# Extra filler matmuls on the tensor engine at the start, before attention, and between layers

A Trainium2 kernel in raw Bass, reviewed for correctness before it was run.

## The reference

~~~python
import jax
import jax.numpy as jnp
from jax import lax
import numpy as np
D_MODEL = 1024
BATCH = 1
SEQ = 128
DEPTH = 2
DEC_BATCH = 1
DEC_SEQ = 1024
PAST_LEN = 128
GRID_W = 64
HEAD_DIM = 64
ATT_HEADS = 8
ATT_KV_HEADS = 2
ATT_GROUP = ATT_HEADS // ATT_KV_HEADS
ATT_WIDTH = ATT_HEADS * HEAD_DIM
KV_WIDTH = ATT_KV_HEADS * HEAD_DIM
M_HEADS = 4
M_DIM = 64
M_WIDTH = M_HEADS * M_DIM
G_GROUPS = 4
G_WIDTH = D_MODEL - ATT_WIDTH - M_WIDTH
CHUNK = 128
Q_BLOCK = 128
D_FF = 4 * D_MODEL
ROPE_BASE = 10000.0
EPS = 1e-6
DEEPNORM_ALPHA = (2 * DEPTH) ** 0.25
DEEPNORM_BETA = (8 * DEPTH) ** -0.25
PROJ_SIZES = (ATT_WIDTH, KV_WIDTH, KV_WIDTH, M_WIDTH, M_WIDTH, M_WIDTH, M_WIDTH, 4 * M_HEADS, G_WIDTH, G_WIDTH)
PROJ_WIDTH = ATT_WIDTH + 2 * KV_WIDTH + 4 * M_WIDTH + 4 * M_HEADS + 2 * G_WIDTH
kernel_name = "hybrid_diffusion_prefix_step"
def layer_norm(x, g, b):
    xf = x.astype(jnp.float32)
    mu = jnp.mean(xf, axis=-1, keepdims=True)
    var = jnp.mean(jnp.square(xf - mu), axis=-1, keepdims=True)
    y = (xf - mu) * lax.rsqrt(var + EPS) * g.astype(jnp.float32) + b.astype(jnp.float32)
    return y.astype(x.dtype)
def rms_norm(x, g):
    xf = x.astype(jnp.float32)
    y = xf * lax.rsqrt(jnp.mean(jnp.square(xf), axis=-1, keepdims=True) + EPS) * g.astype(jnp.float32)
    return y.astype(x.dtype)
def rope_1d(x, ang):
    cos = jnp.cos(ang)[None, :, None, :]
    sin = jnp.sin(ang)[None, :, None, :]
    xa, xb = jnp.split(x.astype(jnp.float32), 2, axis=-1)
    return jnp.concatenate([xa * cos - xb * sin, xa * sin + xb * cos], axis=-1).astype(x.dtype)
def axial_rope(x, rows):
    r, cidx = jnp.meshgrid(jnp.arange(rows, dtype=jnp.float32), jnp.arange(GRID_W, dtype=jnp.float32), indexing='ij')
    n_freq = HEAD_DIM // 4
    inv = ROPE_BASE ** (-jnp.arange(n_freq, dtype=jnp.float32) / n_freq)
    ang_r = r.reshape(-1)[:, None] * inv[None, :]
    ang_c = cidx.reshape(-1)[:, None] * inv[None, :]
    half = HEAD_DIM // 2
    return jnp.concatenate([rope_1d(x[..., :half], ang_r), rope_1d(x[..., half:], ang_c)], axis=-1)
def blocked_attention(q, k, v):
    B, T = q.shape[0], q.shape[1]
    nb = T // Q_BLOCK
    qb = q.reshape(B, nb, Q_BLOCK, ATT_KV_HEADS, ATT_GROUP, HEAD_DIM).transpose(1, 0, 2, 3, 4, 5)
    scale = HEAD_DIM ** -0.5
    def one_block(qblk):
        s = jnp.einsum('bqkgd,bskd->bkgqs', qblk, k).astype(jnp.float32) * scale
        p = jax.nn.softmax(s, axis=-1).astype(v.dtype)
        return jnp.einsum('bkgqs,bskd->bqkgd', p, v)
    o = lax.map(one_block, qb)
    return o.transpose(1, 0, 2, 3, 4, 5).reshape(B, T, ATT_WIDTH)
def mlstm_scan(q, k, v, ig, lf, state):
    B, T, H, D = q.shape
    nc = T // CHUNK
    to_c = lambda a: a.reshape(B, nc, CHUNK, H, D).transpose(1, 0, 3, 2, 4)
    to_cg = lambda a: a.reshape(B, nc, CHUNK, H).transpose(1, 0, 3, 2)
    mask = jnp.tril(jnp.ones((CHUNK, CHUNK), dtype=bool))
    def step(carry, inp):
        C, n, m = carry
        qc, kc, vc, ic, fc = inp
        b = jnp.cumsum(fc, axis=-1)
        logw = jnp.where(mask, b[..., :, None] - b[..., None, :] + ic[..., None, :], -jnp.inf)
        m_t = jnp.maximum(b + m[..., None], jnp.max(logw, axis=-1))
        w = jnp.exp(logw - m_t[..., None])
        s = jnp.einsum('bhtd,bhsd->bhts', qc, kc) * w
        inter = jnp.exp(b + m[..., None] - m_t)
        num = jnp.einsum('bhts,bhse->bhte', s, vc) + inter[..., None] * jnp.einsum('bhtd,bhde->bhte', qc, C)
        den = jnp.sum(s, axis=-1) + inter * jnp.einsum('bhtd,bhd->bht', qc, n)
        h = num / jnp.maximum(jnp.abs(den), jnp.exp(-m_t))[..., None]
        m_new = m_t[..., -1]
        decay = jnp.exp(b[..., -1] + m - m_new)
        wk = jnp.exp(b[..., -1:] - b + ic - m_new[..., None])
        C_new = decay[..., None, None] * C + jnp.einsum('bhs,bhsd,bhse->bhde', wk, kc, vc)
        n_new = decay[..., None] * n + jnp.einsum('bhs,bhsd->bhd', wk, kc)
        return (C_new, n_new, m_new), h
    state = tuple(s.astype(jnp.float32) for s in state)
    final, hs = lax.scan(step, state, (to_c(q), to_c(k), to_c(v), to_cg(ig), to_cg(lf)))
    return hs.transpose(1, 0, 3, 2, 4).reshape(B, T, H, D), final
def mlstm_bidir(q, k, v, o_pre, gates, state_f, state_b):
    B, T = q.shape[0], q.shape[1]
    flip = lambda a: jnp.flip(a, axis=1)
    h_f, st_f = mlstm_scan(q, k, v, gates[:, :, 0], jax.nn.log_sigmoid(gates[:, :, 1]), state_f)
    h_b, st_b = mlstm_scan(flip(q), flip(k), flip(v), flip(gates[:, :, 2]),
                           flip(jax.nn.log_sigmoid(gates[:, :, 3])), state_b)
    h = (h_f + flip(h_b)).reshape(B, T, M_WIDTH)
    return jax.nn.sigmoid(o_pre.astype(jnp.float32)) * h, st_f, st_b
def gmlp_spatial(u, v, ln_g, ln_b, ws, bs):
    B, T, _ = v.shape
    vn = layer_norm(v, ln_g, ln_b)
    vr = vn.reshape(B, T // CHUNK, CHUNK, G_GROUPS, G_WIDTH // G_GROUPS)
    s = jnp.einsum('gts,bcsgd->bctgd', ws, vr) + bs.T[None, None, :, :, None]
    return u * s.reshape(B, T, G_WIDTH)
def modulation(cv, w_mod, b_mod):
    return (jax.nn.silu(cv) @ w_mod + b_mod)[:, None, :]
def trunk_layer(x, mod, p, ctx=None):
    (w_in, q_g, k_g, gate_b, gln_g, gln_b, g_ws, g_bs, w_out, ln1_g, ln1_b, w_ff1, w_ff2, ln2_g, ln2_b) = p
    sh1, sc1, g1, sh2, sc2, g2 = jnp.split(mod, 6, axis=-1)
    B, T, _ = x.shape
    h = x * (1 + sc1) + sh1
    z = h @ w_in
    splits = np.cumsum(PROJ_SIZES)[:-1].tolist()
    qa, ka, va, qm, km, vm, om, gm, ug, vg = jnp.split(z, splits, axis=-1)
    qa = rms_norm(qa.reshape(B, T, ATT_HEADS, HEAD_DIM), q_g)
    ka = rms_norm(ka.reshape(B, T, ATT_KV_HEADS, HEAD_DIM), k_g)
    va = va.reshape(B, T, ATT_KV_HEADS, HEAD_DIM)
    qm = qm.reshape(B, T, M_HEADS, M_DIM).astype(jnp.float32)
    km = km.reshape(B, T, M_HEADS, M_DIM).astype(jnp.float32) * (M_DIM ** -0.5)
    vm = vm.reshape(B, T, M_HEADS, M_DIM).astype(jnp.float32)
    gates = gm.reshape(B, T, 4, M_HEADS).astype(jnp.float32) + gate_b.astype(jnp.float32)
    if ctx is None:
        q_att, k_all, v_all = qa, ka, va
        zero = (jnp.zeros((B, M_HEADS, M_DIM, M_DIM), jnp.float32),
                jnp.zeros((B, M_HEADS, M_DIM), jnp.float32),
                jnp.zeros((B, M_HEADS), jnp.float32))
        st_f, st_b = zero, zero
    else:
        k_c, v_c, st_f, st_b = ctx
        rows = T // GRID_W
        q_att = axial_rope(qa, rows)
        k_all = jnp.concatenate([k_c.astype(x.dtype), axial_rope(ka, rows)], axis=1)
        v_all = jnp.concatenate([v_c.astype(x.dtype), va], axis=1)
    att = blocked_attention(q_att, k_all, v_all)
    m_out, st_f_new, st_b_new = mlstm_bidir(qm, km, vm, om, gates, st_f, st_b)
    g_out = gmlp_spatial(ug, vg, gln_g, gln_b, g_ws, g_bs)
    y = jnp.concatenate([att, m_out.astype(x.dtype), g_out], axis=-1) @ w_out
    x = layer_norm(DEEPNORM_ALPHA * x + g1 * y, ln1_g, ln1_b)
    h2 = x * (1 + sc2) + sh2
    f = jnp.square(jax.nn.relu(h2 @ w_ff1)) @ w_ff2
    x = layer_norm(DEEPNORM_ALPHA * x + g2 * f, ln2_g, ln2_b)
    if ctx is None:
        return x, (ka, va, st_f_new, st_b_new)
    return x, None
def setup_inputs(seed: int = 0) -> dict:
    key = jax.random.key(seed)
    ks = jax.random.split(key, 32)
    nrm = lambda k, shape, s: jax.random.normal(k, shape, jnp.float32) * s
    D = D_MODEL
    gate_off = jnp.array([0.0, 3.0, 0.0, 3.0], jnp.float32)[None, :, None]
    return {
        "x_prompt": nrm(ks[0], (BATCH, SEQ, D), 1.0),
        "x_sample": nrm(ks[1], (DEC_BATCH, DEC_SEQ, D), 1.0),
        "c": nrm(ks[2], (DEC_BATCH, D), 1.0),
        "cache_attn_k": nrm(ks[3], (DEC_BATCH, DEPTH, PAST_LEN, ATT_KV_HEADS, HEAD_DIM), 1.0),
        "cache_attn_v": nrm(ks[4], (DEC_BATCH, DEPTH, PAST_LEN, ATT_KV_HEADS, HEAD_DIM), 1.0),
        "state_mlstm_C": nrm(ks[5], (DEC_BATCH, DEPTH, 2, M_HEADS, M_DIM, M_DIM), 0.1),
        "state_mlstm_n": nrm(ks[6], (DEC_BATCH, DEPTH, 2, M_HEADS, M_DIM), 0.1),
        "state_mlstm_m": nrm(ks[7], (DEC_BATCH, DEPTH, 2, M_HEADS), 0.5),
        "c_ctx": nrm(ks[8], (D,), 1.0),
        "w_mod": nrm(ks[9], (DEPTH, D, 6 * D), 0.5 * D ** -0.5),
        "b_mod": nrm(ks[10], (DEPTH, 6 * D), 0.1),
        "w_in": nrm(ks[11], (DEPTH, D, PROJ_WIDTH), D ** -0.5),
        "q_norm_g": 1.0 + nrm(ks[12], (DEPTH, HEAD_DIM), 0.1),
        "k_norm_g": 1.0 + nrm(ks[13], (DEPTH, HEAD_DIM), 0.1),
        "mlstm_gate_b": gate_off + nrm(ks[14], (DEPTH, 4, M_HEADS), 0.3),
        "gmlp_ln_g": 1.0 + nrm(ks[15], (DEPTH, G_WIDTH), 0.1),
        "gmlp_ln_b": nrm(ks[16], (DEPTH, G_WIDTH), 0.02),
        "gmlp_ws": nrm(ks[17], (DEPTH, G_GROUPS, CHUNK, CHUNK), CHUNK ** -0.5),
        "gmlp_bs": 1.0 + nrm(ks[18], (DEPTH, G_GROUPS, CHUNK), 0.1),
        "w_out": nrm(ks[19], (DEPTH, D, D), DEEPNORM_BETA * D ** -0.5),
        "ln1_g": 1.0 + nrm(ks[20], (DEPTH, D), 0.1),
        "ln1_b": nrm(ks[21], (DEPTH, D), 0.02),
        "w_ff1": nrm(ks[22], (DEPTH, D, D_FF), D ** -0.5),
        "w_ff2": nrm(ks[23], (DEPTH, D_FF, D), DEEPNORM_BETA * D_FF ** -0.5),
        "ln2_g": 1.0 + nrm(ks[24], (DEPTH, D), 0.1),
        "ln2_b": nrm(ks[25], (DEPTH, D), 0.02),
    }
def reference(x_prompt, x_sample, c, cache_attn_k, cache_attn_v, state_mlstm_C, state_mlstm_n, state_mlstm_m,
              c_ctx, w_mod, b_mod, w_in, q_norm_g, k_norm_g, mlstm_gate_b, gmlp_ln_g, gmlp_ln_b, gmlp_ws, gmlp_bs,
              w_out, ln1_g, ln1_b, w_ff1, w_ff2, ln2_g, ln2_b):
    xp, xs = x_prompt, x_sample
    ks_, vs_, Cs_, ns_, ms_ = [], [], [], [], []
    for l in range(DEPTH):
        p = (w_in[l], q_norm_g[l], k_norm_g[l], mlstm_gate_b[l], gmlp_ln_g[l], gmlp_ln_b[l], gmlp_ws[l],
             gmlp_bs[l], w_out[l], ln1_g[l], ln1_b[l], w_ff1[l], w_ff2[l], ln2_g[l], ln2_b[l])
        mod_ctx = modulation(c_ctx[None, :], w_mod[l], b_mod[l])
        xp, (k_l, v_l, sf, sb) = trunk_layer(xp, mod_ctx, p)
        ks_.append(k_l)
        vs_.append(v_l)
        Cs_.append(jnp.stack([sf[0], sb[0]], axis=1))
        ns_.append(jnp.stack([sf[1], sb[1]], axis=1))
        ms_.append(jnp.stack([sf[2], sb[2]], axis=1))
        mod_lat = modulation(c, w_mod[l], b_mod[l])
        ctx = (cache_attn_k[:, l], cache_attn_v[:, l],
               (state_mlstm_C[:, l, 0], state_mlstm_n[:, l, 0], state_mlstm_m[:, l, 0]),
               (state_mlstm_C[:, l, 1], state_mlstm_n[:, l, 1], state_mlstm_m[:, l, 1]))
        xs, _ = trunk_layer(xs, mod_lat, p, ctx)
    new_attn_k = jnp.stack(ks_, axis=1)
    new_attn_v = jnp.stack(vs_, axis=1)
    new_mlstm_C = jnp.stack(Cs_, axis=1)
    new_mlstm_n = jnp.stack(ns_, axis=1)
    new_mlstm_m = jnp.stack(ms_, axis=1)
    return (xp, xs, new_attn_k, new_attn_v, new_mlstm_C, new_mlstm_n, new_mlstm_m)
_drawn_inputs = setup_inputs
def setup_inputs(seed=0):
    import zlib
    import numpy as np
    out = dict(_drawn_inputs(seed))
    spreads = {}
    factors = {'cache_attn_k': 8.0,
     'cache_attn_v': 8.0,
     'state_mlstm_C': 8.0,
     'state_mlstm_n': 8.0,
     'state_mlstm_m': 8.0,
     'q_norm_g': 8.0,
     'gmlp_ln_g': 3.964,
     'gmlp_ln_b': 8.0,
     'gmlp_bs': 4.636}
    for name, (base, spread) in spreads.items():
        noise = np.random.default_rng([zlib.crc32(name.encode()), seed]).standard_normal(out[name].shape)
        drawn = base * np.exp(spread * noise) if base else spread * noise
        out[name] = jnp.asarray(drawn.astype(out[name].dtype))
    for name, factor in factors.items():
        out[name] = (out[name] * factor).astype(out[name].dtype)
    return out
~~~

## The kernel before

This version passed the check below.

Parts that the change does not touch are left out, as marked.

~~~python
from contextlib import ExitStack
import numpy as np
import concourse.bass as bass
from concourse import mybir
ALU = mybir.AluOpType
ACT = mybir.ActivationFunctionType
AX = mybir.AxisListType
F32 = mybir.dt.float32
F32R = mybir.dt.float32r
P = 128
D = 1024
KT = D // P
SEQ = 128
DEC_SEQ = 1024
NS = DEC_SEQ // P
NT = NS + 1
TOK = NT * P
GRP = 3 * P
NL = 2
HD = 64
HQ, HKV = 8, 2
HG = HQ // HKV
MH = 4
FF = 4 * D
HC = 4 * P
NFF = FF // HC
W = 512
EPS = 1e-6
M_SCALE = HD ** -0.5
ALPHA = (2 * NL) ** 0.25
NEG = -1e30
ZQM, ZKM, ZVM, ZOM, ZUG = 0, 256, 512, 768, 1024
ZW = 1280
ZQ, ZK, ZV = 0, 0, 128
SLOTS = 8
W0 = 256 + 4 * MH
G_IN, G_OUT, G_FF = 5, 2, 2 * NFF
GROUPS = G_IN + G_OUT + G_FF
RAW = 4
ROWS = 36
VE = HD + 1
PV = 2 * VE
NG = 2 * NT
N_E = 2 * (NS * NT + 1)
SCORES_AT = {1: 1, 3: 2, 6: 3}
PREP = ((0, 1), (), (2,), ())
PASSES = 6
FREED = (1, 1, 2, 2, 6, 6, 6, 5, 5)
N_P = 2 * NS * PASSES + 2
N_A = 2 * NS * 3
START = 8
NSLOT = 11
NCH = 4
CHUNKS = NL * 3 * NCH
HALVES = ((0, 1, 2, 3), (6, 7, 8, 9), (4, 5, 10, 11))
Z_CHUNKS = {0: (0, 1, 2), 1: (3, 4), 2: (5, 6, 7)}
M_ROWS = 3 * NCH
TURNED_CHUNKS = range(G_IN + G_OUT + 2, G_IN + G_OUT + 2 + 3 * NCH, 2)
FF_CHUNKS = 2
# ... lines 60 to 76 left out
RING = ring_order()
AT = {e: i for i, e in enumerate(RING)}
C_ID, C_MF, C_MB, C_BM, C_SEL, C_SELP = 0, 128, 256, 384, 514, 514 + 8
NCONST = C_SELP + 4 * 128
# ... lines 81 to 90 left out
FIRST_ORDER = ((0, 0), (1, 0), (0, 1), (1, 1), (0, 2), (1, 2)) + tuple((m, g) for m in (2, 3) for g in range(3))
# ... lines 92 to 126 left out
def build(nc, x_in, cond, w_mod, m_slots, b_mod, b_cols, w_slots, consts, rope, cache_k, cache_v, state0, row_in,
          qk_g, gln, ws_t, bs_t, ln_gb, ln_cols, y_out, k_out, v_out, c_out, n_out, m_out):
    zq_dram = nc.dram_tensor("zq_dram", (NT, P, W), F32, kind="Internal").ap()
    zk_dram = nc.dram_tensor("zk_dram", (NT, P, 2 * P), F32, kind="Internal").ap()
    sc_dram = nc.dram_tensor("sc_dram", (D * 2,), F32, kind="Internal").ap()
    gate_dram = nc.dram_tensor("gate_dram", (NL, 2, 2, 2, W), F32, kind="Internal").ap()
    with ExitStack() as ctx:
# ... lines 134 to 242 left out
        put = region(a_m, a_end)
        ident = put("ident", [P])
        idr = put("idr", [P], F32R)
        mkr = put("mkr", [2, P], F32R)
# ... lines 247 to 290 left out
        ps = ctx.enter_context(nc.psum_tensor("ps", [P, 8, 512], F32))
        def sem(name):
            return ctx.enter_context(nc.semaphore(name))
# ... lines 294 to 305 left out
        S = dict((n, sem(n)) for n in names)
# ... lines 307 to 310 left out
        X_BANKS = ((3, 4), (5, 7))
        N_BANKS = ((0, 1), (2, 6))
        T_BANKS = ((4, 5), (6, 7))
        G_BANK, FIRST_BANK = (2, 5), (0, 3)
# ... lines 315 to 414 left out
        def _(sp):
            sp.dma_start(ident[:], consts[:, C_ID:C_ID + P]).then_inc(S["const_ld"], 16)
            sp.dma_start(maskt[:].rearrange("p a b -> p (a b)"), consts[:, C_MF:C_MF + 2 * P]).then_inc(S["const_ld"], 16)
            sp.dma_start(condt[:], cond).then_inc(S["const_ld"], 16)
# ... lines 419 to 443 left out
        def _(pool):
# ... lines 445 to 480 left out
            for L in range(NL):
# ... lines 482 to 582 left out
                def diagonal(G, g, h):
                    pool.wait_ge(S["mx_done"], START + HG * (G + 1) + h + 1)
                    n_ = 1 - g
                    pool.tensor_tensor(dg[:, n_, h], ident[:], nm[:, n_, h:h + 1].broadcast_to([P, P]),
                                       ALU.mult).then_inc(S["dg_done"], 1)
                def step(t, g, nk, pk, nn, prep):
                    G, E, B, A = counts(L, t, g)
# ... lines 590 to 655 left out
        def _(act):
# ... lines 657 to 659 left out
            act.activation(sce[:], condt[:], ACT.Exp, scale=-1.0).then_inc(S["silu_e"], 1)
            act.copy(idr[:], ident[:])
            act.copy(mkr[:], maskt[:]).then_inc(S["mk_done"], 1)
            def hi_of(t, src, count):
# ... lines 664 to 701 left out
            def turned_m(L, n):
                N = NT * L + n
# ... lines 704 to 710 left out
            def weights(L, n, d):
                N = NT * L + n
# ... lines 713 to 724 left out
            for L in range(NL):
# ... lines 726 to 753 left out
                for t in range(NT):
                    if t == NT - 1:
                        turn(0)
                    bank = FIRST_BANK[L] + t % 2
                    act.wait_ge(S["z_ps"], START + 45 * L + t + 1)
                    if not L and t == 0:
# ... lines 760 to 762 left out
                    four = lambda ap, n: ap.rearrange("p (a b c) -> p a b c", a=2, b=2, c=n)[:, :, :, 0:MH]
                    act.copy(four(gt[:, t % 3], 32), four(ps[:, bank, 256:256 + 4 * MH], MH)).then_inc(S["gt_done"], 1)
                    z_tile(L, 0, t, z[:, t, ZUG:ZUG + 256], ps[:, bank, 0:256])
                    if not L and t + 3 < NT:
                        modulated_first(t + 3)
# ... lines 768 to 795 left out
                for s_ in range(2 * NT):
# ... lines 797 to 805 left out
                    if s_ == NT + 1:
                        act.wait_ge(S["kv_out"], 32 * L + 32)
                    bank = 1 if s_ < NT or not t else t % 2
                    z_tile(L, 3 + s_ // NT, t, stg[:, s_ % 2], ps[:, bank, :])
                    if s_ == NT - 1:
                        turn(3, range(RAW, SLOTS))
# ... lines 812 to 844 left out
                def step(t, g, nk, pk, nn, prep):
                    G, E, B, A = counts(L, t, g)
# ... lines 847 to 940 left out
        def _(dve):
# ... lines 942 to 950 left out
            dve.tensor_tensor(sc[:], sce[:], condt[:], ALU.mult).then_inc(S["mod_ready"], 1)
            def mod_rows(m, bank):
                dve.wait_ge(S["mod_ps"], KT * (m + 1))
                if m < NCH:
# ... lines 955 to 964 left out
                for j in range(4):
                    r = slice(32 * j, 32 * j + 2)
                    ins = dve.tensor_tensor(modr[r, :], ps[r, bank, m % NCH * P:(m % NCH + 1) * P], b[r, :], ALU.add)
                ins.then_inc(S["mod_row"], 1)
            def mod_columns(m, bank, at=0):
                k, c = kind_of(m), m % NCH
                dve.wait_ge(S["mod_tp"], len([n for n in range(m + 1) if kind_of(n) < 2]))
                for j in range(4):
                    o = 32 * k + 8 * j + c
                    src = ps[:, bank, at + 32 * j:at + 32 * j + 2]
                    if j < 2:
                        ins = dve.tensor_copy(modc[:, o:o + 5:4], src)
# ... lines 977 to 1016 left out
            for L in range(NL):
# ... lines 1018 to 1057 left out
                N = DEC_SEQ
# ... lines 1059 to 1180 left out
                def weighted(n):
                    N = NT * L + n
# ... lines 1183 to 1195 left out
                def numbers_read(n):
                    N = NT * L + n
# ... lines 1198 to 1314 left out
                def queries_lo(G, g):
                    dve.wait_ge(S["q_hi_done"], G + 1)
                    dve.tensor_tensor(q_lo[0:HD, g], ps[0:HD, 7, :].rearrange("p (a b) -> p a b", b=P),
                                      q_hi[0:HD, g].bitcast(F32), ALU.subtract).then_inc(S["q_lo_done"], 1)
                def maximum(G, g, h, nk, bank=0):
                    dve.wait_ge(S["s_ps"], START + HG * G + h + 1)
                    i_ = ps[:, bank:bank + 3, :].rearrange("p a b -> p (a b)")[:, 0:NT * P].unsqueeze(1) if nk == NT else ps[:, 0:1, 0:P]
                    dve.tensor_reduce(nm[:, g, h:h + 1], i_, AX.XY, ALU.max, negate=True).then_inc(S["mx_done"], 1)
                def maxima(G, g):
# ... lines 1324 to 1349 left out
                def step(t, g, nk, pk, nn, prep):
                    G, E, B, A = counts(L, t, g)
# ... lines 1352 to 1576 left out
        def _(pe):
            for n in ("mod_ps", "u_ps", "m_tp", "m_D", "m_S", "m_num", "z_ps", "f_ps", "h_ps", "o_out", "s_ps", "pv_done", "ot_ps", "w_used"):
                if n != "mod_ps":
                    pe.sem_inc(S[n], START)
            pe.wait_ge(S["const_ld"], 48)
            pe.wait_ge(S["mod_ready"], 1)
            own(pe)
            def mod_slots(m, ks, bank):
                c = m % NCH
                if m and ks[0] == 0:
                    pe.wait_ge(S["mod_row"], m)
                for k in ks:
                    if m < NCH:
                        src = modw[m][:, k]
                        pe.wait_ge(mod_w_ld[m], 16)
                    else:
                        n = m * KT + k
                        src = w_raw[:, AT["m", n] % RAW]
                        pe.wait_ge(w_ld[AT["m", n] % RAW], landed("m", n))
                    for j in range(4):
                        mm = pe.matmul(ps[32 * j:32 * j + 2, bank, c * P:(c + 1) * P], sc[:, k, :], src[:, j * P:(j + 1) * P],
                                       start=(k == 0), stop=(k == KT - 1))
                    mm.then_inc(S["mod_ps"], 1)
            def mod_turn(m, bank, at=0):
                pe.wait_ge(S["mod_row"], m + 1)
                before = len([n for n in range(m) if kind_of(n) < 2])
                if before:
                    pe.wait_ge(S["mod_col"], before)
                pe.transpose(ps[:, bank, at:at + 98], modr[0:98, :], ident[0:98, 0:98]).then_inc(S["mod_tp"], 1)
            for m in range(NCH):
                mod_slots(m, range(KT), 6)
                mod_turn(m, 7)
            def product(out, a_hi, a_lo, b_hi, b_lo, first, last, used=None):
                mm = pe.matmul(out, a_hi, b_hi, start=first, stop=False)
                if used is not None:
                    mm.then_inc(used, 1)
                pe.matmul(out, a_hi, b_lo, start=False, stop=False)
                return pe.matmul(out, a_lo, b_hi, start=False, stop=last)
            def dense(L, g, t, bank, cols_, wait_w, last_tile, done):
                out = ps[:, bank, 0:cols_]
                a = slice(t * P, (t + 1) * P)
                for k in range(KT):
                    if wait_w:
                        pe.wait_ge(S["w_lo_done"], slot(L, g, k) + 1)
                    mm = product(out, hi[:, k, a], lo[:, k, a], w_hi[:, k, 0:cols_], w_lo[:, k, 0:cols_],
                                 k == 0, k == KT - 1, S["w_used"] if last_tile and k else None)
                mm.then_inc(done, 1)
            def next_turned(l, t):
                pe.wait_ge(S["xn_done"], 2 * NT * l + NT + t + 1)
                pe.wait_ge(S["r_done"], START + 12 * NFF * (l + 1))
                pe.wait_ge(S["hi_done"], 2 * NT * (l + 1) + t - 1)
                for k in range(KT):
                    mm = pe.transpose(ps[:, N_BANKS[t % 2][k // 4], (k % 4) * P:(k % 4 + 1) * P], x_half(t, k // 4)[:, (k % 4) * P:(k % 4 + 1) * P], ident[:])
                mm.then_inc(S["xT_ps"], 1)
            for L in range(NL):
                def first_turned(t):
                    if t % 3 == 0:
                        pe.wait_ge(x_ld[t // 3], 16)
                    if t == 1:
                        pe.wait_ge(S["mod_col"], NCH)
                    if t > 1:
                        pe.wait_ge(S["hi_done"], t - 1)
                    for k in range(KT):
                        mm = pe.transpose(ps[:, T_BANKS[t % 2][k // 4], (k % 4) * P:(k % 4 + 1) * P], acc[:, t, k * P:(k + 1) * P], ident[:])
                    mm.then_inc(S["xT_ps"], 1)
                def gates_row(t):
                    pe.wait_ge(S["gt_done"], NT * L + t + 1)
                    if t % 3 == 0 and t:
                        pe.wait_ge(S["gr_done"], 3 * L + t // 3)
                    pe.transpose(ps[:, G_BANK[L], t % 3 * P:(t % 3 + 1) * P], gt[:, t % 3], ident[:]).then_inc(S["gt_tp"], 1)
                if not L:
                    for t in range(2):
                        first_turned(t)
                else:
                    pe.wait_ge(S["f_acc"], START + 18 * NFF * L)
                def first_modulation(t):
                    i, at = t // 2, t % 2 * 4
                    if i and not at:
                        pe.wait_ge(S["mod_col"], NCH + i)
                    if i < 3:
                        mod_slots(NCH + i, range(at, at + 4), 3)
                def modulation(c, t):
                    here = Z_CHUNKS.get(c, ()) if L == 0 else ()
                    if not here or t == 0 or c == 0:
                        return
                    n, w_ = (2, 4) if len(here) == 3 else (3, 3)
                    i, at = (t - 1) // n, (t - 1) % n * w_
                    if i < len(here):
                        mod_slots(NCH + here[i], range(at, min(at + w_, KT)), 3)
                    if 0 < i <= len(here) and at == 0 and kind_of(NCH + here[i - 1]) < 2:
                        mod_turn(NCH + here[i - 1], 2)
                def rows_T():
                    pe.wait_ge(S["act_row"], 2 * L + 2)
                    own(pe)
                    for t in range(NT):
                        for q, r in enumerate((ri, rf, r_r, r_d)):
                            o = (t % 3) * 4 * ROWS + q * ROWS
                            pe.transpose(ps[:, 4 + t // 3, o:o + ROWS], r[:, t * P:(t + 1) * P], ident[0:ROWS, 0:ROWS])
                    pe.wait_ge(S["ml_ld"], 32 * L + 32)
                    for j in range(4):
                        mm = pe.matmul(ps[:, 7, j * NT:(j + 1) * NT], selp[0:ROWS, j], mrow[:, 4], start=True, stop=True)
                    mm.then_inc(S["rt_ps"], 1)
                def states(n):
                    pe.wait_ge(S["u_v"], NT * L + n + 1)
                    pe.wait_ge(S["u_kw"], NT * L + n + 1)
                    pe.wait_ge(S["u_done"], START + NT * L + n - 1)
                    if n == 0:
                        pe.wait_ge(S["row_free"], L + 1)
                    for d in range(2):
                        for p_ in range(2):
                            mm = pe.matmul(ps[:, 4 + 2 * (n % 2) + d, p_ * PV:(p_ + 1) * PV], kws[n % 2][:, d, p_ * P:(p_ + 1) * P],
                                           vexts[n % 2][:, 2 * p_:2 * p_ + 2, :].rearrange("p a b -> p (a b)"), start=True, stop=True)
                    mm.then_inc(S["u_ps"], 1)
                def turned_m(n):
                    pe.wait_ge(S["m_sw"], START + NT * L + n)
                    for p_ in range(2):
                        pe.transpose(ps[:, 2, p_ * P:(p_ + 1) * P], z[:, n, ZQM + p_ * P:ZQM + (p_ + 1) * P], ident[:])
                        mm = pe.transpose(ps[:, 2, (2 + p_) * P:(3 + p_) * P], z[:, n, ZKM + p_ * P:ZKM + (p_ + 1) * P], ident[:])
                    mm.then_inc(S["m_tp"], 1)
                def decay_m(n, d):
# ... lines 1697 to 1730 left out
                for c in range(G_IN):
                    for t in range(NT):
                        x = 9 * c + t
                        s_ = x - 27
                        bank = x % 2 if s_ < 0 else 1 if s_ < NT or not t else t % 2
                        if not (L or c) and t + 2 < NT:
                            first_turned(t + 2)
                        if not c:
                            bank = FIRST_BANK[L] + t % 2
                            pe.wait_ge(S["h_done"], START + 2 * NT * L + t + 1)
                        pe.wait_ge(S["z_done"], START + 45 * L + x - (1 if s_ < 1 or s_ > NT + 2 else 0))
                        if s_ == NT + 2:
                            pe.wait_ge(S["gm_done"], NT * (L + 1))
                        dense(L, c, t, bank, W if c else W0, t == 0, t == NT - 1, S["z_ps"])
                        if L and not x:
                            next_turned(L - 1, 8)
                        if 1 <= x <= NT:
                            gates_row(x - 1)
                        if not (L or c):
                            if t in (2, 4, 6):
                                mod_turn(NCH + t // 2 - 1, 3, GRP)
                            if t < 6:
                                first_modulation(t)
                        modulation(c, t)
                        if c == 1 and t == 6:
                            rows_T()
                        if c == 2 and t:
                            states(t - 1)
                        if s_ == 0:
                            states(NS)
                        if s_ >= 2 and s_ % 2 == 0:
                            numerators_m(s_ // 2 - 1)
                        if s_ >= 0 and s_ % 2 == 0:
                            turned_m(s_ // 2)
                        if s_ > 0 and s_ % 2:
                            scores_m(s_ // 2)
                        if 1 <= s_ <= NT:
                            gmlp(s_ - 1)
                        if s_ >= 0:
                            decay_m(s_ // 2, s_ % 2)
                def keys_T(n):
                    src = keys_of(n) if n < NS else kvt[:, 0] if n == NS else keys_of(NS)
                    if n == NS:
                        pe.wait_ge(S["at_ld"], 48 * L + 48)
                    pe.wait_ge(S["k_lo"], START + 10 * L + n - 3)
                    for v in range(HKV):
                        mm = pe.transpose(ps[0:HD, n % 4, v * P:(v + 1) * P], src[:, v * HD:(v + 1) * HD], ident[:])
                    mm.then_inc(S["kd_ps"], 1)
                pe.wait_ge(S["kd_done"], 2 * (L + 1))
                pe.wait_ge(S["z_done"], START + 45 * (L + 1))
                own(pe)
                for n in range(2):
                    keys_T(n)
                numerators_m(NS)
                def busy(n, bank):
                    for _ in range(n):
                        pe.matmul(ps[HD:P, bank, 256:256 + P], ident[:, 0:HD], ident[:], start=True, stop=True)
                for n in range(2, 6):
                    keys_T(n)
                def queries_T(G, g):
                    pe.wait_ge(S["qd_done"], G + 1)
                    pe.wait_ge(S["oy_done"], START + G - 2)
                    for h in range(HG):
                        mm = pe.transpose(ps[:, 7, h * P:(h + 1) * P], qd[:, g * HG + h].rearrange("p a b -> p (a b)"), ident[:])
                    mm.then_inc(S["q_ps"], 1)
                def scores(G, g, h, nk, pk, bank=0):
                    pe.wait_ge(S["mx_done"], START + HG * G + h - (1 if bank or not pk and G % NG == 0 else 0))
                    if h == 0:
                        pe.wait_ge(S["q_hi_done"], G + 1)
                    tiles = kst[:, g, 0:NS * P].rearrange("p (a b c) -> p a b c", b=2, c=P)
                    for b in range(2):
                        a = key_rows(b)
                        pe.matmul(ps[:, bank + b, :], q_hi[a, g, h], tiles[a, :, b], start=True, stop=True)
                    a = key_rows(NS)
                    pe.matmul(ps[:, bank + 2, 0:P], q_hi[a, g, h], kst[a, g, NS * P:NT * P], start=True, stop=True).then_inc(S["s_ps"], 1)
                def scores_last(G, g):
                    pe.wait_ge(S["mx_done"], START + HG * G)
                    pe.wait_ge(S["q_hi_done"], G + 1)
                    for h in range(HG):
                        mm = pe.matmul(ps[:, 0, h * P:(h + 1) * P], q_hi[:, g, h], kst[:, g, NT * P:(NT + 1) * P], start=True, stop=True)
                    mm.then_inc(S["s_ps"], HG)
                def scores_T(G, E, g, j, nk, pk):
                    if j == 0:
                        pe.wait_ge(S["q_lo_done"], START + G + 1)
                        pe.wait_ge(S["mb_done"], G + 1)
                    pe.wait_ge(S["ex_done"], START + E + j - 1)
                    k2 = slice((j if nk == NT else NT) * P, (j + 1 if nk == NT else NT + 1) * P)
                    out = ps[:, 3 + (j + g) % 2, :]
                    pe.matmul(out, kst[:, g, k2], q_hi[:, g].rearrange("p a b -> p (a b)"), start=True, stop=False)
                    pe.matmul(out, kst2[:, g, k2], q_lo[:, g].rearrange("p a b -> p (a b)"), start=False, stop=True).then_inc(S["st_ps"], 1)
                def shift(G, g):
                    pe.wait_ge(S["dg_done"], HG * G + HG)
                    pe.matmul(ps[:, 0, :], one_r[:], dg[:, g].rearrange("p a b -> p (a b)"), start=True, stop=True).then_inc(S["mb_ps"], 1)
                def side(j, w, bank, weights, moving, start, stop):
                    return pe.matmul(ps[j:j + w, bank, :], weights, moving, start=start, stop=stop)
                def pairs(G, E, g, i):
                    if i == 0:
                        pe.wait_ge(S["o_cp"], START + G)
                    pe.wait_ge(S["ex_done"], START + E + 2 * i + 2)
                    side(0, HD, 5, vst[:, g, 2 * i], pr[:, 2 * i], i == 0, False)
                    side(HD, HD, 5, vst[:, g, 2 * i + 1], pr[:, 2 * i + 1], i == 0, i == 3).then_inc(S["pv_done"], 1)
# ... lines 1832 to 1853 left out
                def outputs_T(G):
                    pe.wait_ge(S["o_cp"], START + G + 1)
                    for h in range(HG):
                        pe.transpose(ps[:, 7, h * P:(h + 1) * P], o_s[:, h * P:(h + 1) * P], ident[:])
                def sums_T(G, n=1):
                    pe.wait_ge(S["sm_cp"], START + G + 1)
                    for h in range(HG):
                        mm = pe.transpose(ps[:, 6, h * P:(h + 1) * P], sm_s[:, h * P:(h + 1) * P], ident[:])
                    mm.then_inc(S["ot_ps"], n)
                def step(t, g, nk, pk, nn, prep):
                    G, E, B, A = counts(L, t, g)
                    e1, a1 = E - pk, A - (3 if pk > 1 else 0)
                    for j in range(nk):
                        scores_T(G, E, g, j, nk, pk)
                        if not pk and j == 1:
                            queries_T(G + 1, 1 - g)
                        if nn and j == min(1, nk - 1):
                            if nn > 1:
                                scores(G + 1, 1 - g, 0, nn, pk)
                            else:
                                scores_last(G + 1, 1 - g)
                        if pk > 1 and j == min(1, nk - 1):
                            pairs(G - 1, e1, 1 - g, 3)
                            ninth(G - 1, e1, 1 - g)
                            row_sums(a1, 1 - g)
                        if pk > 1 and j == min(3, nk - 1):
                            if nn:
                                pe.wait_ge(S["q_lo_done"], START + G + 2)
                            outputs_T(G - 1)
                        if pk > 1 and j == min(5, nk - 1):
                            sums_T(G - 1)
                        for key, h in SCORES_AT.items():
                            if nn > 1 and j == min(key, nk - 1):
                                scores(G + 1, 1 - g, h, nn, pk)
                        if nk > 1 and j == 6:
                            for i in range(3):
                                pairs(G, E, g, i)
                        if nn and j == max(nk - 3, 0):
                            shift(G + 1, 1 - g)
                    if nn and prep is not None:
                        queries_T(G + 2, g)
                pe.wait_ge(S["m_read"], L + 1)
                queries_T(NG * L, 0)
                for n in range(6, 10):
                    keys_T(n)
                busy(3, 6)
                pe.wait_ge(S["k_lo"], START + 10 * (L + 1))
                for h in range(HG):
                    scores(NG * L, 0, h, NT, 0, 3 * (h % 2))
                    busy(3, 6)
                busy(4, 6)
                shift(NG * L, 0)
                busy(4, 6)
                pe.wait_ge(S["k_ones"], L + 1)
                pe.wait_ge(S["v_st"], L + 1)
                walk(pe, L, step)
                def y_turned(t):
                    pe.wait_ge(S["y_lo"], START + NT * L + t - 1)
                    pe.wait_ge(S["oy_done"], START + NG * L + 2 * t + 2)
                    for k in range(KT):
                        c = (ZQ + k * P) if k < 4 else (ZOM + (k - 4) * P) if k < 6 else (ZUG + (k - 6) * P)
                        mm = pe.transpose(ps[:, X_BANKS[t % 2][k // 4], (k % 4) * P:(k % 4 + 1) * P], zq[:, t, c:c + P] if k < 4 else z[:, t, c:c + P], ident[:])
                    mm.then_inc(S["yT_ps"], 1)
                def x_turned(t):
                    pe.wait_ge(S["xn_done"], 2 * NT * L + t + 1)
                    pe.wait_ge(S["hi_done"], 2 * NT * L + NT + t - 1)
                    for k in range(KT):
                        mm = pe.transpose(ps[:, X_BANKS[t % 2][k // 4], (k % 4) * P:(k % 4 + 1) * P], x_half(t, k // 4)[:, (k % 4) * P:(k % 4 + 1) * P], ident[:])
                    mm.then_inc(S["xT_ps"], 1)
                values_last(NG * (L + 1) - 1, N_E * (L + 1) - 1)
                y_turned(0)
                outputs_T(NG * (L + 1) - 1)
                sums_T(NG * (L + 1) - 1, 2)
                pe.wait_ge(S["oy_done"], START + NG * (L + 1))
                y_turned(1)
                for t in range(NT):
                    if t + 2 < NT:
                        y_turned(t + 2)
                    pe.wait_ge(S["y_lo"], START + NT * L + t + 1)
                    pe.wait_ge(S["xr_half"], START + 18 * L + t - 2)
                    dense(L, 5, t, t % 3, W, t == 0, t == NT - 1, S["o_out"])
                for t in range(NT):
                    pe.wait_ge(S["xr_half"], START + 18 * L + 9 + t - 2)
                    dense(L, 6, t, t % 3, W, t == 0, t == NT - 1, S["o_out"])
                    if t >= 2:
                        x_turned(t - 2)
                def first_product(i):
                    if not i:
                        pe.wait_ge(S["xr_half"], START + 18 * L + 18)
                    for j, (m, g, ks) in enumerate(hidden_blocks() if i else first_blocks()):
                        b = place_of(i, m, g)
                        if not i and not m and not ks[0]:
                            if g == 1:
                                x_turned(7)
                            pe.wait_ge(S["h_done"], START + 2 * NT * L + NT + 3 * g + 3)
                        if not i and j == 5:
                            x_turned(8)
                        n = 12 * (NFF * L + i) + b
                        a = slice(g * GRP, (g + 1) * GRP)
                        if ks[0] == 0:
                            pe.wait_ge(S["r_done"], START + n - 2)
                        for k in ks:
                            if b == 0:
                                pe.wait_ge(S["w_lo_done"], slot(L, 2 * i + 7, k) + 1)
                            freed = b == 11 and k not in (0, KT // 2) or b == 9 and k == KT // 2
                            mm = product(ps[:, b % 3, 0:GRP], w_hi[:, k, m * P:(m + 1) * P], w_lo[:, k, m * P:(m + 1) * P],
                                         hi[:, k, a], lo[:, k, a], k == 0, k == KT - 1, S["w_used"] if freed else None)
                        if ks[-1] < KT - 1:
                            continue
                        mm.then_inc(S["h_ps"], 1)
                def second_product(i, by_halves):
                    order = output_blocks(by_halves)
                    for s_, (t, hf_) in enumerate(order):
                        n = 18 * (NFF * L + i) + s_
                        if s_ in (0, 6, 12):
                            pe.wait_ge(S["flo_done"], START + 12 * (NFF * L + i) + 10 + s_ // 6)
                        pe.wait_ge(S["f_acc"], START + n - 2)
                        for m in range(4):
                            if t == 0:
                                pe.wait_ge(S["w_lo_done"], slot(L, 2 * i + 8, 4 * hf_ + m) + 1)
                            if by_halves:
                                freed = t == NT - 1 and m or (t, hf_, m) == (NT - 3, 1, 0)
                            else:
                                freed = t == NT - 1 and (m or hf_)
                            mm = product(ps[:, 3 + s_ % 3, :], hidden_hi(m, t, t + 1)[:, 0], hidden_lo(m, t, t + 1)[:, 0], w_hi[:, 4 * hf_ + m, :], w_lo[:, 4 * hf_ + m, :],
                                         m == 0, m == 3, S["w_used"] if freed else None)
                        mm.then_inc(S["f_ps"], 1)
                        if not by_halves and L < NL - 1 and t >= 2 and hf_:
                            next_turned(L, t - 2)
                def gates_turned():
                    pe.wait_ge(S["mod_gate"], NCH)
                    own(pe)
                    pe.transpose(ps[0:32, 6, 0:P], gcol[:].rearrange("p j g c -> p (j g c)"), ident[:]).then_inc(S["gate_tp"], 1)
                for i in range(NFF):
                    if i == NFF - 1 and L < NL - 1:
                        gates_turned()
                    first_product(i)
                    second_product(i, i < NFF - 1)
                if L < NL - 1:
                    next_turned(L, 7)
_INS = ["x_in", "cond", "w_mod", "m_slots", "b_mod", "b_cols", "w_slots", "consts", "rope", "cache_k", "cache_v", "state0", "row_in",
        "qk_g", "gln", "ws_t", "bs_t", "ln_gb", "ln_cols"]
_OUTS = [(NT, P, D), (NL, P, P), (NL, P, P), (NL, 2, MH, HD, HD), (NL, 2, MH, HD, 1), (NL, 2, MH, 1)]
def layout(x_prompt, x_sample, c, cache_attn_k, cache_attn_v, state_mlstm_C, state_mlstm_n, state_mlstm_m,
           c_ctx, w_mod, b_mod, w_in, q_norm_g, k_norm_g, mlstm_gate_b, gmlp_ln_g, gmlp_ln_b, gmlp_ws, gmlp_bs,
           w_out, ln1_g, ln1_b, w_ff1, w_ff2, ln2_g, ln2_b):
    f = np.float32
    a = {k: np.asarray(v) for k, v in locals().items() if k != "f"}
    out = {}
    out["x_in"] = np.concatenate([a["x_sample"].reshape(NS, P, D), a["x_prompt"].reshape(1, P, D)])
    out["cond"] = np.stack([a["c_ctx"].reshape(KT, P), a["c"].reshape(KT, P)], -1).transpose(1, 0, 2)
    wm = a["w_mod"].reshape(NL, KT, P, 12, NCH, P)[:, :, :, np.array(HALVES)].transpose(0, 3, 5, 1, 2, 4, 6)
    wm = wm.reshape(CHUNKS, KT, P, W)
    out["w_mod"] = wm[0:NCH].transpose(0, 2, 1, 3)
    by_rows = wm[NCH:M_ROWS].reshape((M_ROWS - NCH) * KT, P, W)
    turned = wm[M_ROWS:].reshape(CHUNKS - M_ROWS, KT, P, 4, P).transpose(0, 3, 4, 2, 1)
    turned = turned.reshape(CHUNKS - M_ROWS, 4, P, 2, W).transpose(0, 1, 3, 2, 4)
    out["m_slots"] = np.concatenate([by_rows, turned.reshape((CHUNKS - M_ROWS) * KT, P, W)])
    bm = a["b_mod"].reshape(NL, 12, NCH, P)[:, np.array(HALVES)].transpose(0, 1, 3, 2, 4).reshape(CHUNKS, 4, P)
    b_rows = np.zeros((CHUNKS, 4, 32, P), f)
    b_rows[:, :, 0:2] = bm[:, :, None]
    out["b_mod"] = b_rows.reshape(CHUNKS, P, P)[:M_ROWS]
    out["b_cols"] = bm[M_ROWS:].reshape((CHUNKS - M_ROWS) * 4, P).T
    o = np.cumsum([0, 512, 128, 128, 256, 256, 256, 256, 16, 256, 256])
    qa, ka, va, qm, km, vm, om, gm, ug, vg = (a["w_in"][:, :, o[i]:o[i + 1]] for i in range(10))
    first = np.zeros((NL, D, W), f)
    first[:, :, 0:256] = ug
    for i, kind in enumerate((0, 2, 1, 3)):
        first[:, :, 256 + i * MH:256 + (i + 1) * MH] = gm[:, :, kind * MH:(kind + 1) * MH]
    slots = np.zeros((NL * GROUPS * SLOTS, P, W), f)
    for l in range(NL):
        groups = [first[l], np.concatenate([qm[l], km[l]], -1), np.concatenate([vm[l], om[l]], -1),
                  np.concatenate([ka[l], va[l], vg[l]], -1), qa[l], a["w_out"][l][:, :W], a["w_out"][l][:, W:]]
        groups = [g.reshape(KT, P, W) for g in groups]
        for i in range(NFF):
            groups.append(a["w_ff1"][l][:, i * HC:(i + 1) * HC].reshape(KT, P, W))
            w2 = a["w_ff2"][l][i * HC:(i + 1) * HC].reshape(HC // P, P, 2, W)
            groups.append(w2.transpose(2, 0, 1, 3).reshape(SLOTS, P, W))
        for g, v in enumerate(groups):
            s = (l * GROUPS + g) * SLOTS
            slots[s:s + SLOTS] = v
    out["w_slots"] = slots
    out["consts"] = constants()
    out["rope"] = rope_tables()
    out["cache_k"] = a["cache_attn_k"].reshape(NL, P, P)
# ... lines 2039 to 2061 left out
def program(nc, arrays):
    args = [nc.dram_tensor(f"in_{n}", v.shape, F32, kind="ExternalInput").ap() for n, v in arrays.items()]
    args += [nc.dram_tensor(f"out_{i}", s, F32, kind="ExternalOutput").ap() for i, s in enumerate(_OUTS)]
# ... lines 2065 to 2077 left out
~~~

## The change

The change keeps the tensor engine's clock warm through stretches where it would wait on other engines. The `busy` helper is lifted to the top of the PE program. It issues throw-away identity matmuls into columns 256:384 of partitions 64:128 of a chosen PSUM bank. New bursts cover the first transposes of layer 0, the wait for the last mLSTM numerators and the hand-over between layers, and the bursts ahead of the attention walk grow longer. No result is read and no semaphore is incremented.

~~~diff
--- before.py
+++ after.py
@@ -1620,8 +1620,11 @@
                         pe.wait_ge(S["w_lo_done"], slot(L, g, k) + 1)
                     mm = product(out, hi[:, k, a], lo[:, k, a], w_hi[:, k, 0:cols_], w_lo[:, k, 0:cols_],
                                  k == 0, k == KT - 1, S["w_used"] if last_tile and k else None)
                 mm.then_inc(done, 1)
+            def busy(n, bank):
+                for _ in range(n):
+                    pe.matmul(ps[HD:P, bank, 256:256 + P], ident[:, 0:HD], ident[:], start=True, stop=True)
             def next_turned(l, t):
                 pe.wait_ge(S["xn_done"], 2 * NT * l + NT + t + 1)
                 pe.wait_ge(S["r_done"], START + 12 * NFF * (l + 1))
                 pe.wait_ge(S["hi_done"], 2 * NT * (l + 1) + t - 1)
@@ -1646,8 +1649,9 @@
                     pe.transpose(ps[:, G_BANK[L], t % 3 * P:(t % 3 + 1) * P], gt[:, t % 3], ident[:]).then_inc(S["gt_tp"], 1)
                 if not L:
                     for t in range(2):
                         first_turned(t)
+                    busy(8, 1)
                 else:
                     pe.wait_ge(S["f_acc"], START + 18 * NFF * L)
                 def first_modulation(t):
                     i, at = t // 2, t % 2 * 4
@@ -1780,12 +1784,10 @@
                 pe.wait_ge(S["z_done"], START + 45 * (L + 1))
                 own(pe)
                 for n in range(2):
                     keys_T(n)
+                busy(6, 2)
                 numerators_m(NS)
-                def busy(n, bank):
-                    for _ in range(n):
-                        pe.matmul(ps[HD:P, bank, 256:256 + P], ident[:, 0:HD], ident[:], start=True, stop=True)
                 for n in range(2, 6):
                     keys_T(n)
                 def queries_T(G, g):
                     pe.wait_ge(S["qd_done"], G + 1)
@@ -1895,14 +1897,14 @@
                 pe.wait_ge(S["m_read"], L + 1)
                 queries_T(NG * L, 0)
                 for n in range(6, 10):
                     keys_T(n)
-                busy(3, 6)
+                busy(8, 6)
                 pe.wait_ge(S["k_lo"], START + 10 * (L + 1))
                 for h in range(HG):
                     scores(NG * L, 0, h, NT, 0, 3 * (h % 2))
                     busy(3, 6)
-                busy(4, 6)
+                busy(10, 6)
                 shift(NG * L, 0)
                 busy(4, 6)
                 pe.wait_ge(S["k_ones"], L + 1)
                 pe.wait_ge(S["v_st"], L + 1)
@@ -1989,9 +1991,11 @@
                         gates_turned()
                     first_product(i)
                     second_product(i, i < NFF - 1)
                 if L < NL - 1:
+                    busy(10, 7)
                     next_turned(L, 7)
+                    busy(8, 7)
 _INS = ["x_in", "cond", "w_mod", "m_slots", "b_mod", "b_cols", "w_slots", "consts", "rope", "cache_k", "cache_v", "state0", "row_in",
         "qk_g", "gln", "ws_t", "bs_t", "ln_gb", "ln_cols"]
 _OUTS = [(NT, P, D), (NL, P, P), (NL, P, P), (NL, 2, MH, HD, HD), (NL, 2, MH, HD, 1), (NL, 2, MH, 1)]
 def layout(x_prompt, x_sample, c, cache_attn_k, cache_attn_v, state_mlstm_C, state_mlstm_n, state_mlstm_m,
~~~

## The check

The check is the build for the chip, then a run in the instruction-level simulator with its race detector on. The run must end, and the outputs must be finite and agree with the reference within bounds. The ways it can end:

A. it passes
B. a data race: two accesses to the same memory (SBUF, PSUM or DRAM) that nothing orders, a PSUM bank conflict among them
C. a semaphore race: a wait that different increments can meet, or an increment or clear that is not ordered with a wait and can change what the wait sees
D. deadlock or hang: instructions wait on each other for ever, whether the build finds the cycle, the simulator stops, or the run times out
E. NaN or inf turns up in an output or on the way
F. wrong values: finite, but they differ from the reference by more than the check allows
G. a read of memory that was never written or still holds another tile's data, or an access out of bounds
H. the build refuses the kernel: no space, an operand or instruction that the hardware rules do not allow, or a check of the builder such as low-precision accumulation
I. the chip stops the program with an error

## The review, before the run

The filler reads only `ident`, which is loaded before `pe.wait_ge(S["const_ld"], 48)` passes and is used by transposes throughout. It carries no `then_inc`, so every semaphore total stays as before. The shape (64 weight columns, 128 moving columns, output starting at partition 64) is that of the existing calls. The helper is now defined before its first use. What remains is who owns each target bank.

**`busy(8, 1)`, layer 0 start.** Modulation uses banks 6 and 7, and `first_turned(0)` and `first_turned(1)` use banks 4 to 7. Bank 1 is first used by `dense` at t = 1 (`FIRST_BANK[0] + t % 2`), on the same engine, with `start` at k = 0. Safe.

**`busy(8, 6)` and `busy(10, 6)`.** These use the same bank, partitions and positions as the old `busy(3, 6)` and `busy(4, 6)`, behind `pe.wait_ge(S["m_read"], L + 1)`. Only the repeat counts grow. Safe.

**`busy(10, 7)` and `busy(8, 7)`, end of layer 0.** At this point `second_product` uses banks 3 to 5, `next_turned` uses 0, 1, 2 and 6, and `gates_turned` uses 6. PE itself last wrote bank 7 in `x_turned(7)`. Its readers are behind the `h_done` wait `START + 2 * NT * L + NT + 3 * g + 3` at g = 2, which is all nine tiles. In layer 1 the next users of bank 7 are `rows_T` and `states`, written by PE itself. Safe.

**`busy(6, 2)`, before `numerators_m(NS)`.** This is the least trusted place.
- The visible writer of bank 2 in this phase is `turned_m(n)`, which fills all 512 columns on 128 partitions.
- It waits on `m_sw >= START + NT * L + n`, meaning tile n-1 has finished. The name and the count fit DVE's `weighted(n-1)`, which multiplies the scores by the decay weights. That is what would be needed if `scores_m` also writes bank 2, alternating with `turned_m`: even `s_` turned, odd `s_` scores.
- Bank accounting supports this. Bank 0 is gMLP, as shown by the `gm_done` wait at `s_ == NT + 2`, and bank 1 is z. Numerators for two directions plausibly take banks 4 to 7, as `states` does. That leaves 2 and 3 for turned, scores and decay.
- The old order fits too. `keys_T(0)` and `keys_T(1)`, in banks 0 and 1, came before `numerators_m(NS)`. `keys_T(2)` and `keys_T(3)`, in banks 2 and 3, came after it, with `k_lo` thresholds that are already met. The wait inside `numerators_m(NS)` appears to be what frees banks 2 and 3.

On the last trip (`s_` = 17) PE issues `dense`, then `scores_m(8)`, then `decay_m(8, 1)`. After that it waits for `kd_done` and `z_done >= START + 45 * (L + 1)`. The second covers z evacuation (5 × 9 = 45), which does not depend on `decay_m(8, 1)`. `kd_done` belongs to key preparation. Neither visibly orders DVE's read of the tile 8 scores.

If those scores are in bank 2, the filler overwrites partitions 64:128, columns 256:384 (the third of four 128-column blocks) while `weighted(8)` may still read them. The Trainium skill's PSUM page says a TensorE write concurrent with a VectorE read in one bank and quadrant is a collision. Here the read also has no happens-before edge. The half-partition choice protects only against `keys_T`, which uses partitions 0:64.

If `scores_m` uses another bank, bank 2 holds only the turned q and k. `scores_m(8)` must already have waited for their copies, and the burst is harmless. The bodies of `scores_m`, `numerators_m` and `weighted` are not shown, so this stays an inference.

**Numerics and uninitialised reads.** Filler values are 0 or 1, and no intended reader consumes them.

Chances: A 35, B 55, C 1, D 1, E 1, F 4, G 1, H 1, I 1.
Forecast: B.

## The result

The version failed with a data race.

~~~text
PsumBankConflict: PSUM bank conflict (core 0): DVE READ(ps) and the earlier PE WRITE(ps) both use PSUM bank 2, partitions 64-95, and nothing orders them: the earlier instruction is PE instruction #1955 and engine DVE is only synchronized with PE instructions through #1945. Two engines may not access one 2048-byte PSUM bank within the same 32-partition quadrant at the same time, reads included and whether or not their bytes overlap (here partitions 64-127 on PE and 0-127 on DVE): the bank is one single-ported RAM per partition and the hardware does not arbitrate. On trn2 the NEFF runs to completion and NRT reports TRAINIUM_NC_ERROR_TYPE_PSUM_COLLISION (NRT_EXEC_COMPLETED_WITH_ERR, code 1004), a colliding read can return corrupted data and a colliding Activation or DVE write is mostly dropped; measured for every pairing of a PE write, an Activation read or write and a DVE read or write in one block, clean across quadrants and across banks. Order the two with a semaphore wait, or put them on different banks. (neuron-cc's scheduler fences such pairs, in a pass concourse does not run; Tile serializes the accesses to each PSUM bank.)
Prior Instruction I-14786 :  PE Matmult out=[dt.float32@ps_set+263424:[[4096, 64], [1, 128]]] in=[dt.float32@ident_123_set:[[128, 128], [1, 128]], dt.float32@ident_123_set:[[128, 128], [1, 64]]] start_tensor_calc=True stop_tensor_calc=True tile_size=(128, 64) tile_position=(0, 64) 
Current Instruction I-7198 : DVE TensorTensor wait:S[m_w]>=26 out=[dt.float32@wt_89_set:[[1024, 128], [1, 512]]] in=[dt.float32@ps_set+1024:[[4096, 128], [1, 512]], dt.float32@wt_89_set:[[1024, 128], [1, 512]]] op=AluOpType.mult 
~~~

## The repair

A later version passed the same check. Against the failing version:

~~~diff
--- before.py
+++ after.py
@@ -1779,19 +1779,18 @@
                     pe.wait_ge(S["k_lo"], START + 10 * L + n - 3)
                     for v in range(HKV):
                         mm = pe.transpose(ps[0:HD, n % 4, v * P:(v + 1) * P], src[:, v * HD:(v + 1) * HD], ident[:])
                     mm.then_inc(S["kd_ps"], 1)
                 pe.wait_ge(S["kd_done"], 2 * (L + 1))
                 pe.wait_ge(S["z_done"], START + 45 * (L + 1))
                 own(pe)
                 for n in range(2):
                     keys_T(n)
-                busy(6, 2)
                 numerators_m(NS)
                 for n in range(2, 6):
                     keys_T(n)
                 def queries_T(G, g):
                     pe.wait_ge(S["qd_done"], G + 1)
                     pe.wait_ge(S["oy_done"], START + G - 2)
                     for h in range(HG):
                         mm = pe.transpose(ps[:, 7, h * P:(h + 1) * P], qd[:, g * HG + h].rearrange("p a b -> p (a b)"), ident[:])
                     mm.then_inc(S["q_ps"], 1)
~~~

## Why

The cause is one added line, `busy(6, 2)`, placed after `keys_T(0)` and `keys_T(1)` and before `numerators_m(NS)`.

**The PE side of the message.** The write address is `ps_set+263424`. A row of `ps` is 8 × 512 = 4096 elements, and 263424 = 64 × 4096 + 1280. So the write starts at partition 64, and 1280 = 2 × 512 + 256 puts it in bank 2, column 256. The pattern `[[4096, 64], [1, 128]]` covers 64 partitions and 128 columns, and both inputs are `ident`. This is `ps[HD:P, bank, 256:256 + P]` with bank 2, and `busy(6, 2)` is the only filler call that names bank 2.

**The layer.** The write is PE instruction #1955. The feed-forward products of layer 0 alone take 8 × (12 × 24 + 18 × 12) = 4032 matmuls, so the write comes before their end. It belongs to layer 0's burst.

**The DVE side.** The read starts at element 1024, which is bank 2, column 0. It covers 128 partitions and all 512 columns, and multiplies them into `wt`. That is four blocks of 128, as many as `MH`. It fits the weighting of the mLSTM scores, whose code is not printed. Its wait `S[m_w]>=26` equals 8 + 2 × 9, which fits tile 8 if that semaphore starts at `START` and rises twice a tile. No quoted line confirms this.

**The order on PE.** In the last trip (c = 4, t = 8) x is 44 and `s_` is 17. PE issues `dense`, then `scores_m(8)`, then `decay_m(8, 1)`. After the loop it waits on `S["kd_done"]` and on `S["z_done"]` at `START + 45 * (L + 1)`, then turns two key tiles into banks 0 and 1, then runs the filler. The `z_done` count is 5 × 9 evacuations of the projection. Neither wait makes PE wait for DVE's read of the scores. Within the loop, `turned_m(n)` takes `pe.wait_ge(S["m_sw"], START + NT * L + n)` before it rewrites bank 2. After `turned_m(8)`, the ninth, no other follows in the layer to take that wait, and the filler takes none itself.

DVE is not ordered behind the filler either: it is synchronized with PE only through #1945. The simulator met the filler's write first and DVE's read second, with partitions 64-95 as the first shared quadrant. In that order the filler's identity values land in columns 256:384 of partitions 64:128, inside what DVE then reads as scores.

**The repair.** It deletes `busy(6, 2)` and nothing else. PE then goes from `keys_T(1)` straight to `numerators_m(NS)`, as in the first passing version, and the next printed write to bank 2 is in `keys_T(2)` after it. This cures the fault, because the stray write is gone. The lifted helper and the bursts on banks 1, 6 and 7 stay in the passing version, so they had no part in it.

**Not settled.** Which of the six filler matmuls is #1955 is not shown, nor which PE instruction #1945 is. The wait inside `numerators_m(NS)` that protects `keys_T(2)` is inferred from the two passing versions. Moving the burst after `numerators_m(NS)` might also be safe, but that was not run.

## On a chip

It can fail there too. The Trainium skill's PSUM page says that a TensorE write and a VectorE read overlapping in one bank and quadrant raise `PSUM_COLLISION`, end the run with status 1004 and mostly give the reader wrong data. By the code, a filler that lands before the read replaces part of the scores with identity values even without an overlap in time; neither outcome was run on a chip.

## The review in hindsight

The forecast was right in letter and place. The deciding step was listing what PE waits for between `scores_m(8)` and the filler: "Neither visibly orders DVE's read of the tile 8 scores." Together with the bank accounting that made bank 2 a possible place for the scores, this gave the conflict the tool reported, down to partitions 64:128 and columns 256:384. Reading the old order, with `keys_T(2)` in bank 2 after `numerators_m(NS)`, as a sign of what frees the bank fits the repair, which returns to that order.

The bursts it closed as safe on banks 1, 6 and 7 remain in the passing version.

The remark that the half-partition choice protects only against `keys_T` agrees with the report: within one bank it gives no cover against a DVE read over all 128 partitions. The review wrote that `weighted(8)` "may still read them"; in the simulator that read came after the filler's write.

## What to carry to other kernels

A throw-away matmul is still a PSUM write, so check that it is ordered after the last access to its bank by another engine and before the next one, even if nobody reads its result. When a filler is inserted or moved, check the final trip of the preceding loop: the wait that guards reuse of the bank often sits in the next trip, and after the last one it may go untaken. Count ownership by bank and 32-partition quadrant; unused columns give no protection from another engine's access to the same bank and quadrant, and using half the partitions gives none from an access that covers all of them.
